# A change to a kernel

A Trainium2 kernel in Tile for eight cores. Each change is traced through the code before it is run; then its result is given, and at the end why.

## The inputs

From the reference program:

~~~python
D_MODEL = 1024
BATCH = 1
SEQ = 256
DEPTH = 2
GRID_W = 64
CTX_LEN = 256
RET_HEADS = 4
RET_QK_HEAD = 128
RET_V_HEAD = 256
RET_QK_WIDTH = RET_HEADS * RET_QK_HEAD
RET_V_WIDTH = RET_HEADS * RET_V_HEAD
CONV_WIDTH = 1024
CONV_TAPS = 3
D_FF = 2816
CHUNK = 128
N_MOD = 9
ROPE_BASE = 10000.0
NORM_EPS = 1e-6
IN_SECTIONS = (RET_QK_WIDTH, RET_V_WIDTH, RET_QK_WIDTH, RET_V_WIDTH, CONV_WIDTH, CONV_WIDTH, CONV_WIDTH, D_MODEL, D_MODEL)
IN_WIDTH = 2 * RET_QK_WIDTH + 2 * RET_V_WIDTH + 3 * CONV_WIDTH + 2 * D_MODEL
KV_WIDTH = RET_QK_WIDTH + RET_V_WIDTH
kernel_name = "hybrid_retention_shortconv_macaron_dit"
_drawn_inputs = setup_float32
def setup_float32(seed: int = 0) -> dict:
    key = jax.random.key(0)
    ks = jax.random.split(key, 20)
    def nrm(k, shape, scale=1.0):
        return jax.random.normal(k, shape, jnp.float32) * scale
    base_decay = jnp.log1p(-jnp.power(2.0, -5.0 - jnp.arange(RET_HEADS, dtype=jnp.float32)))
    return {
        "x": nrm(ks[0], (BATCH, SEQ, D_MODEL)),
        "c": nrm(ks[1], (BATCH, D_MODEL)),
        "ctx": nrm(ks[2], (BATCH, CTX_LEN, D_MODEL)),
        "c_ctx": nrm(ks[3], (D_MODEL,)),
        "norm_w": 1.0 + nrm(ks[4], (DEPTH, 3, D_MODEL), 0.05),
        "w_mod": nrm(ks[5], (DEPTH, D_MODEL, N_MOD * D_MODEL), 0.3 * D_MODEL ** -0.5),
        "b_mod": nrm(ks[6], (DEPTH, N_MOD * D_MODEL), 0.02),
        "ffn1_w_up": nrm(ks[7], (DEPTH, D_MODEL, 2 * D_FF), D_MODEL ** -0.5),
        "ffn1_w_down": nrm(ks[8], (DEPTH, D_FF, D_MODEL), D_FF ** -0.5),
        "w_in": nrm(ks[9], (DEPTH, D_MODEL, IN_WIDTH), D_MODEL ** -0.5),
        "ret_log_decay": base_decay[None, None, :] * (1.0 + nrm(ks[10], (DEPTH, 2, RET_HEADS), 0.05)),
        "conv_w": nrm(ks[11], (DEPTH, CONV_TAPS, CONV_WIDTH), CONV_TAPS ** -0.5),
        "w_ret_out": nrm(ks[12], (DEPTH, RET_V_WIDTH, D_MODEL), RET_V_WIDTH ** -0.5),
        "w_conv_out": nrm(ks[13], (DEPTH, CONV_WIDTH, D_MODEL), CONV_WIDTH ** -0.5),
        "w_out": nrm(ks[14], (DEPTH, D_MODEL, D_MODEL), D_MODEL ** -0.5),
        "ffn2_w_up": nrm(ks[15], (DEPTH, D_MODEL, 2 * D_FF), D_MODEL ** -0.5),
        "ffn2_w_down": nrm(ks[16], (DEPTH, D_FF, D_MODEL), D_FF ** -0.5),
        "final_norm_w": 1.0 + nrm(ks[17], (D_MODEL,), 0.05),
    }
def setup_float32(seed=0):
    import zlib
    import numpy as np
    out = dict(_drawn_inputs(seed))
    spreads = {}
    factors = {'c_ctx': 3.007, 'norm_w': 2.982}
    for name, (base, spread) in spreads.items():
        noise = np.random.default_rng([zlib.crc32(name.encode()), seed]).standard_normal(out[name].shape)
        drawn = base * np.exp(spread * noise) if base else spread * noise
        out[name] = __import__('jax').numpy.asarray(drawn.astype(out[name].dtype))
    for name, factor in factors.items():
        out[name] = (out[name] * factor).astype(out[name].dtype)
    return out
def setup_inputs():
    return {k: jnp.asarray(v).astype(jnp.bfloat16) for k, v in setup_float32(0).items()}
~~~

## The kernel

This version passes the check below.

~~~python
import math
import numpy as np
import concourse.bass as bass
from concourse import mybir
from concourse.kernels.custom_comms import mesh
BF = mybir.dt.bfloat16
F32 = mybir.dt.float32
I32 = mybir.dt.int32
ACT = mybir.ActivationFunctionType
OP = mybir.AluOpType
G8 = [list(range(8))]
P, KT, T, TS = 128, 8, 256, 32
FF = 352
EPS = 1e-6
KSZ = (128, 128, 96)
K4 = ((0, 2), (2, 4), (4, 6), (6, 8))
K8 = tuple((k, k + 1) for k in range(8))
K5 = ((0, 2), (2, 3), (3, 5), (5, 6), (6, 8))
def input_shard_spec():
    ax = ("core_a", "core_b", "hbm")
    return {"x": (None, ax, None), "ctx": (None, ax, None)}
def rope_tables():
    n_freq = 32
    inv = (10000.0 ** (-np.arange(n_freq, dtype=np.float32) / n_freq)).astype(np.float32)
    tok = np.arange(256)
    cos = np.zeros((128, 256), np.float32)
    sin = np.zeros((128, 256), np.float32)
    for blk, pos in ((0, tok // 64), (64, tok % 64)):
        ang = pos[None, :].astype(np.float32) * inv[:, None]
        cos[blk:blk + 32] = np.cos(ang)
        cos[blk + 32:blk + 64] = np.cos(ang)
        sin[blk:blk + 32] = -np.sin(ang)
        sin[blk + 32:blk + 64] = np.sin(ang)
    return cos, sin
def rel_tables():
    j = np.arange(128)[:, None, None]
    rf = np.zeros((2, 128, 4, 128), np.float32)
    rb = np.zeros((2, 128, 4, 128), np.float32)
    mf = np.zeros((2, 128, 4, 128), np.float32)
    mb = np.zeros((2, 128, 4, 128), np.float32)
    for half in range(2):
        i = half * 128 + np.arange(128)[None, None, :]
        jt = np.arange(2)[None, :, None]
        key = jt * 128 + j
        rf[half, :, 0:2] = i + 256 - key
        rb[half, :, 0:2] = 256 - i + key
        mf[half, :, 0:2] = 1.0
        mb[half, :, 0:2] = 1.0
        rf[half, :, 2:4] = np.maximum(i - key, 0)
        rb[half, :, 2:4] = np.maximum(key - i, 0)
        mf[half, :, 2:4] = (i >= key)
        mb[half, :, 2:4] = (key >= i)
    return np.concatenate([rf, rb], 2).reshape(2, 128, 1024), np.concatenate([mf[:, :, 2:], mb[:, :, 2:]], 2).reshape(2, 128, 512)
def kernel(tc, ins, outs):
    nc = tc.nc
    out = outs[0]
    cos_np, sin_np = rope_tables()
    rel_np, msk_np = rel_tables()
    rot_np = np.stack([np.concatenate([cos_np, sin_np, cos_np[:, a:a + 128], sin_np[:, a:a + 128]], 1) for a in (0, 128)])
    rot_d = nc.inline_tensor(rot_np, name="rot_tab")
    rel_d = nc.inline_tensor(np.concatenate([rel_np, msk_np], 2).astype(np.float16), name="rel_tab")
    import ml_dtypes
    eps_hi = float(np.float32(EPS).astype(ml_dtypes.bfloat16))
    eps_lo = float(np.float32(EPS - eps_hi).astype(ml_dtypes.bfloat16))
    perm = np.zeros((128, 128), np.float32)
    for p in range(128):
        perm[p ^ 32, p] = 1.0
    cst = np.concatenate([np.eye(128, dtype=np.float32), perm], 1).astype(ml_dtypes.bfloat16)
    cst_d = nc.inline_tensor(cst, name="cst_tab")
    import contextlib
    with contextlib.ExitStack() as es:
        wp = es.enter_context(tc.sbuf_pool(name="wp", bufs=1))
        cp = es.enter_context(tc.sbuf_pool(name="cp", bufs=1))
        ap = es.enter_context(tc.sbuf_pool(name="ap", bufs=2))
        pA = es.enter_context(tc.psum_pool(name="pA", bufs=5))
        pB = es.enter_context(tc.psum_pool(name="pB", bufs=2))
        es.enter_context(tc.manual_schedule(engines={mybir.EngineType.PE, mybir.EngineType.DVE, mybir.EngineType.Activation}))
        sp_pid = nc.sync.partition_id()
        dv_pid = nc.vector.partition_id()
        sp_h = nc.sync.snap(sp_pid // 2)
        sp_half = nc.sync.snap(sp_pid % 2)
        def ld(dst, src):
            nc.sync.dma_start(out=dst, in_=src)
        warm = cp.tile([128, 8], F32, name="warm")
        nc.vector.memset(warm[:], 0.0)
        cc = cp.tile([18, 128], BF, name="cc")
        ld(cc[0:8, :], ins["c"][0].rearrange("(k p) -> k p", p=128))
        ld(cc[8:16, :], ins["c_ctx"][:].rearrange("(k p) -> k p", p=128))
        bm = [ins["b_mod"][l].rearrange("(t p) -> t p", p=128) for l in range(2)]
        ld(cc[16:18, :], bm[0][bass.ds(sp_pid * 2, 2), :])
        cst_t = cp.tile([128, 256], BF, name="cst_t")
        nc.scalar.dma_start(out=cst_t[:], in_=cst_d[:, :])
        ident = cst_t[:, 0:128]
        permt = cst_t[:, 128:256]
        xin = {}
        for s, nm in (("x", "x"), ("c", "ctx")):
            xin[s] = ap.tile([32, 1024], BF, name="xin_" + s, tag="b4", bufs=8)
            nc.scalar.dma_start(out=xin[s][:], in_=ins[nm][0])
        nc.scalar.activation(warm[:], warm[:], ACT.Silu)
        rot = cp.tile([128, 768], F32, name="rot")
        cos_k, sin_k, cos_q, sin_q = rot[:, 0:256], rot[:, 256:512], rot[:, 512:640], rot[:, 640:768]
        wmA = wp.tile([128, 8, 256], BF, name="wmA", tag="wd", bufs=2)
        wm0 = ins["w_mod"][0].rearrange("(k p) m -> p k m", p=128)
        wm1 = ins["w_mod"][1].rearrange("(k p) m -> p k m", p=128)
        for k in range(0, 8, 4):
            ld(wmA[:, k:k + 4], wm0[:, k:k + 4, bass.ds(sp_pid * 256, 256)])
        st = cp.tile([78, 128], BF, name="st")
        ld(st[0:48, :], ins["norm_w"].rearrange("l i (k p) -> (l i k) p", p=128))
        ld(st[48:56, :], ins["final_norm_w"].rearrange("(k p) -> k p", p=128))
        ld(st[56:62, :], ins["conv_w"].rearrange("l t c -> (l t) c")[:, bass.ds(sp_pid * 128, 128)])
        ld(st[62:69, :], bm[0][bass.ds(sp_pid * 7 + 16, 7), :])
        ld(st[69:78, :], bm[1][bass.ds(sp_pid * 9, 9), :])
        rmt = ap.tile([128, 1536], mybir.dt.float16, name="rmt", tag="b4", bufs=8)
        lgb = cp.tile([128, 4], BF, name="lgb")
        W = {}
        def load_up(l, f):
            wu = wp.tile([128, 2, 8, FF], BF, name="wu", tag="wu", bufs=2)
            src = ins["ffn%d_w_up" % f][l].rearrange("(k p) m -> p k m", p=128)
            for a, b in (K5 if (l, f) == (0, 1) else K8):
                for ab in range(2):
                    ld(wu[:, ab, a:b], src[:, a:b, bass.ds(sp_pid * FF + ab * 2816, FF)])
            W["u", l, f] = wu
        def load_down(l, f):
            wd = wp.tile([128, 3, 1024], BF, name="wd", tag="wd", bufs=2)
            src = ins["ffn%d_w_down" % f][l]
            z = 512 if (l, f) == (0, 1) else 256
            for k in range(3):
                for a in range(0, 1024, z):
                    ld(wd[0:KSZ[k], k, a:a + z], src[bass.ds(sp_pid * FF + k * 128, KSZ[k]), a:a + z])
            W["d", l, f] = wd
        def load_mix(l):
            KM = K8 if l else K5
            src = ins["w_in"][l].rearrange("(k p) m -> p k m", p=128)
            wk = wp.tile([128, 8, 128], BF, name="wk", tag="wk", bufs=2)
            wv = wp.tile([128, 8, 256], BF, name="wv", tag="wv", bufs=2)
            wq = wp.tile([128, 8, 128], BF, name="wq", tag="wq", bufs=2)
            wg = wp.tile([128, 8, 256], BF, name="wg", tag="wg", bufs=2)
            wc = wp.tile([128, 5, 8, 128], BF, name="wc", tag="wc", bufs=2)
            for a, b in KM:
                ld(wk[:, a:b], src[:, a:b, bass.ds(sp_h * 128, 128)])
            for a, b in KM:
                ld(wq[:, a:b], src[:, a:b, bass.ds(sp_h * 128 + 1536, 128)])
            for a, b in KM:
                ld(wv[:, a:b], src[:, a:b, bass.ds(sp_h * 256 + 512, 256)])
            for c in (1, 2, 0):
                for a, b in KM:
                    ld(wc[:, c, a:b], src[:, a:b, bass.ds(sp_pid * 128 + 3072 + c * 1024, 128)])
            for a, b in KM:
                ld(wg[:, a:b], src[:, a:b, bass.ds(sp_h * 256 + 2048, 256)])
            for c in (3, 4):
                for a, b in KM:
                    ld(wc[:, c, a:b], src[:, a:b, bass.ds(sp_pid * 128 + 3072 + c * 1024, 128)])
            wro = wp.tile([128, 8, 128], BF, name="wro", tag="wro", bufs=2)
            wco = wp.tile([128, 8, 128], BF, name="wco", tag="wco", bufs=2)
            for t, n in ((wro, "w_ret_out"), (wco, "w_conv_out")):
                s2 = ins[n][l].rearrange("(k p) m -> p k m", p=128)
                for a, b in KM:
                    ld(t[:, a:b], s2[:, a:b, bass.ds(sp_pid * 128, 128)])
            wo = wp.tile([128, 1024], BF, name="wo", tag="wo", bufs=2)
            for a in (0, 512):
                ld(wo[:, a:a + 512], ins["w_out"][l][bass.ds(sp_pid * 128, 128), a:a + 512])
            W["m", l] = (wk, wv, wq, wg, wc, wro, wco, wo)
        def load_mod(wsrc, n, base):
            w = wp.tile([128, 8, 1152], BF, name="wmB", tag="wmB", bufs=1)
            h = n * 128 // (2 if n == 7 else 3)
            for k in range(8):
                for a in range(0, n * 128, h):
                    ld(w[:, k, a:a + h], wsrc[:, k, bass.ds(sp_pid * (n * 128) + (base + a), h)])
            return w
        load_up(0, 1)
        lsrc = ins["ret_log_decay"].rearrange("l d h -> (l d) h")[:, bass.ds(sp_h, 1)]
        ld(lgb[:].unsqueeze(2), lsrc.partition_broadcast(128))
        for a in range(3):
            ld(rmt[:, a * 512:(a + 1) * 512], rel_d[bass.ds(sp_half, 1), :, a * 512:(a + 1) * 512].rearrange("a p f -> p (a f)"))
        load_down(0, 1)
        wmB = load_mod(wm0, 7, 2048)
        for a in range(3):
            ld(rot[:, a * 256:(a + 1) * 256], rot_d[bass.ds(sp_half, 1), :, a * 256:(a + 1) * 256].rearrange("a p f -> p (a f)"))
        clk = {"t": 0.0}
        def mm(o, w, m, start, stop, n):
            nc.tensor.matmul(o, w, m, start=start, stop=stop)
            clk["t"] += max(n, 64) / 1950.0
        def acc(o, w, y, n, kk=8):
            for k in range(kk):
                mm(o, w(k), y(k), k == 0, k == kk - 1, n)
        pd = pB.tile([128, 512], F32, name="pd", tag="pm", bufs=1)
        wfill = cp.tile([128, 448], BF, name="wfill")
        nc.vector.memset(wfill[:], 0.0)
        turn = {"x": 0, "c": 0}
        def strm(s):
            turn[s] ^= 1
            return s + str(turn[s])
        ones = cp.tile([128, 128], BF, name="ones")
        nc.vector.memset(ones[:], 1.0 / 1024.0)
        ones2 = cp.tile([128, 128], BF, name="ones2")
        nc.vector.memset(ones2[:], 1.0 / 256.0)
        one2 = cp.tile([2, 128], BF, name="one2")
        nc.vector.memset(one2[:], 1.0)
        epsr = cp.tile([2, 128], BF, name="epsr")
        nc.vector.memset(epsr[0:2, :], eps_lo)
        nc.vector.memset(epsr[0:1, :], eps_hi)
        pt = pB.tile([128, 18], BF, name="pt", tag="pb")
        nc.tensor.transpose(pt[:], cc[:], cst_t[0:18, 0:18])
        cT = cp.tile([128, 8, 2], BF, name="cT")
        nc.scalar.activation(cT[:], pt[:, 0:16].rearrange("p (c k) -> p k c", c=2), ACT.Silu)
        vecA = cp.tile([128, 2], F32, name="vecA")
        nc.vector.tensor_copy(vecA[:], pt[:, 16:18])
        xr = {}
        for s in ("x", "c"):
            px = pB.tile([128, 8, 32], BF, name="px", tag="pb")
            for k in range(8):
                nc.tensor.transpose(px[:, k, :], xin[s][:, k * 128:(k + 1) * 128], cst_t[0:32, 0:32])
            xr[s] = cp.tile([128, 8, 32], F32, name="xr_" + s)
            nc.vector.tensor_copy(xr[s][:], px[:])
        def mods(wt, n, bias, name):
            ps = pd[:, 448:448 + n * 2].rearrange("p (t c) -> p t c", c=2)
            for t in range(n):
                for k in range(8):
                    mm(ps[:, t, :], wt[:, k, t * 128:(t + 1) * 128], cT[:, k, :], k == 0, k == 7, 2)
                if t % 3 == 2 and n > 2:
                    yield U(0.0)
            sd = cp.tile([128, n * 2], F32, name="sd_" + name)
            nc.vector.tensor_tensor(sd[:].rearrange("p (t c) -> p t c", c=2), ps, bias.unsqueeze(2).to_broadcast([128, n, 2]), OP.add)
            rv = cp.tile([128, 8, n * 2], F32, name="rv_" + name)
            mesh.tile_mesh_allgather_device(tc, rv[:], sd[:], "R p f -> S p R f", replica_groups=G8, stream="m")
            MV[name] = rv[:].rearrange("p r (t c) -> p (r t) c", c=2)
        MV = {}
        AB = {}
        def derive(l, i, s, mv, base):
            ci = 0 if s == "x" else 1
            sh = mv[:, base:base + 8, ci]
            sc = mv[:, base + 8:base + 16, ci]
            A = cp.tile([128, 8], F32, name="A_%d%d%s" % (l, i, s))
            w = vec[:, (l * 3 + i) * 8:(l * 3 + i) * 8 + 8]
            nc.vector.scalar_tensor_tensor(A[:], sc, 1.0, w, OP.add, OP.mult)
            AB[l, i, s] = (A, sh)
        GT = {}
        def derive_gate(l, i, s, mv, base):
            ci = 0 if s == "x" else 1
            g = cp.tile([128, 8], F32, name="G_%d%d%s" % (l, i, s))
            nc.vector.tensor_scalar(g[:], mv[:, base:base + 8, ci], 0.5, None, OP.mult)
            GT[l, i, s] = g
        def bc_f(a):
            return a.unsqueeze(2).to_broadcast([128, 8, 32])
        def rsqrt(dst, x, n):
            y = ap.tile([128, 128], F32, name="rqy", tag="rqy", bufs=2)
            nc.vector.tensor_scalar(y[:, 0:n].bitcast(I32), x.bitcast(I32), -0.5, float(0x5F375A86), OP.mult, OP.add)
            t = ap.tile([128, 128], F32, name="rqt", tag="rqt", bufs=2)
            for it in range(2):
                nc.vector.scalar_tensor_tensor(t[:, 0:n], x, -0.5, y[:, 0:n], OP.mult, OP.mult)
                nc.vector.tensor_tensor(t[:, 0:n], t[:, 0:n], y[:, 0:n], OP.mult)
                nc.vector.scalar_tensor_tensor(dst if it == 1 else y[:, 0:n], t[:, 0:n], 1.5, y[:, 0:n], OP.add, OP.mult)
        def norm_send(s, A, B, send):
            sq = ap.tile([128, 8, 32], BF, name="sq", tag="sq")
            nc.scalar.activation(sq[:], xr[s][:], ACT.Square)
            xa = ap.tile([128, 8, 32], F32, name="xa", tag="xa_" + s, bufs=1)
            nc.vector.tensor_tensor(xa[:], xr[s][:], bc_f(A), OP.mult)
            yield V(L_SQ)
            ps = pB.tile([128, 32], F32, name="psn", tag="pb")
            for k in range(8):
                mm(ps[:], ones[:], sq[:, k, :], k == 0, False, 32)
            mm(ps[:], one2[:], epsr[:, 0:32], False, True, 32)
            rs = ap.tile([128, 32], F32, name="rs", tag="rs")
            rsqrt(rs[:], ps[:], 32)
            rb = rs[:].unsqueeze(1).to_broadcast([128, 8, 32])
            if B is None:
                nc.vector.tensor_tensor(send, xa[:], rb, OP.mult)
            else:
                nc.vector.tensor_tensor(xa[:], xa[:], rb, OP.mult)
                nc.vector.tensor_tensor(send, xa[:], bc_f(B), OP.add)
        class U(float):
            level = 1
        class V(U):
            level = 0
        L_SQ, L_NORM, L_A2A, L_ACT = 1.4, 5.8, 4.2, 1.1
        Y = {}
        def startup_norm(pt2):
            ps = pB.tile([128, 64], F32, name="psn", tag="pb")
            for j, s in enumerate(("x", "c")):
                sq = ap.tile([128, 8, 32], BF, name="sq", tag="sq")
                nc.scalar.activation(sq[:], xr[s][:], ACT.Square)
                for k in range(8):
                    mm(ps[:, j * 32:(j + 1) * 32], ones[:], sq[:, k, :], k == 0, False, 32)
                mm(ps[:, j * 32:(j + 1) * 32], one2[:], epsr[:, 0:32], False, True, 32)
            nc.tensor.transpose(pt2[:], st[:], cst_t[0:78, 0:78])
            rs = ap.tile([128, 64], F32, name="rs2", tag="rs2", bufs=1)
            rsqrt(rs[:], ps[:], 64)
            return rs
        def startup_send(s, rs):
            derive(0, 0, s, MV["a"], 0)
            A, B = AB[0, 0, s]
            xa = ap.tile([128, 8, 32], F32, name="xa", tag="xa_" + s, bufs=1)
            nc.vector.tensor_tensor(xa[:], xr[s][:], rs.unsqueeze(1).to_broadcast([128, 8, 32]), OP.mult)
            sd = ap.tile([128, 256], BF, name="ysend", tag="ysend")
            nc.vector.tensor_tensor(xa[:], xa[:], bc_f(A[:]), OP.mult)
            nc.vector.tensor_tensor(sd[:].rearrange("p (k t) -> p k t", k=8), xa[:], bc_f(B), OP.add)
            yb = ap.tile([128, 8, 256], BF, name="yb", tag="b4", bufs=8)
            mesh.tile_mesh_allgather_device(tc, yb[:], sd[:], "R p f -> S p R f", replica_groups=G8, stream=strm(s))
            Y[s] = yb[:].rearrange("p r (k t) -> p r k t", k=8)
        def masks():
            lg = cp.tile([128, 4], F32, name="lg")
            nc.vector.tensor_copy(lg[:], lgb[:])
            lns = cp.tile([128, 1], F32, name="lns")
            nc.vector.memset(lns[:], -0.5 * math.log(128.0))
            for l in range(2):
                e = [ap.tile([128, 512], F32, name="dexp%d" % d, tag="mg", bufs=2) for d in range(2)]
                for d in range(2):
                    nc.scalar.activation(e[d][:], rmt[:, d * 512:(d + 1) * 512], ACT.Exp, scale=lg[:, 2 * l + d:2 * l + d + 1], bias=lns[:])
                    nc.vector.tensor_tensor(e[d][:, 256:512], e[d][:, 256:512], rmt[:, 1024 + d * 256:1280 + d * 256], OP.mult)
                dm = cp.tile([128, 512], F32, name="DM%d" % l)
                nc.vector.tensor_tensor(dm[:], e[0][:], e[1][:], OP.add)
                DM.append(dm)
            nc.scalar.activation(warm[:], warm[:], ACT.Silu)
        def norm_gather(s, l, i):
            A, B = AB[l, i, s]
            sd = ap.tile([128, 256], BF, name="ysend", tag="ysend")
            yield from norm_send(s, A[:], B, sd[:].rearrange("p (k t) -> p k t", k=8))
            yb = ap.tile([128, 8, 256], BF, name="yb", tag="b4", bufs=8)
            mesh.tile_mesh_allgather_device(tc, yb[:], sd[:], "R p f -> S p R f", replica_groups=G8, stream=strm(s))
            Y[s] = yb[:].rearrange("p r (k t) -> p r k t", k=8)
            yield L_NORM
        def reduce_update(s, ds, late_gate):
            ar = ap.tile([128, 8, 256], BF, name="ar", tag="b4", bufs=8)
            mesh.tile_mesh_alltoall_device(tc, ar[:], ds[:], replica_groups=G8, stream=strm(s))
            yield V(L_A2A)
            if late_gate is not None:
                yield ("ev", "mod0")
            ps = pB.tile([128, 256], F32, name="pssum", tag="pb")
            acc(ps[:], lambda r: ident, lambda r: ar[:, r, :], 256)
            psv = ps[:].rearrange("p (k t) -> p k t", k=8)
            if late_gate is not None:
                tmp = ap.tile([128, 8, 32], F32, name="tmpu", tag="e1", bufs=8)
                nc.vector.tensor_tensor(tmp[:], psv, bc_f(late_gate()), OP.mult)
                nc.vector.tensor_tensor(xr[s][:], xr[s][:], tmp[:], OP.add)
            else:
                nc.vector.tensor_tensor(xr[s][:], xr[s][:], psv, OP.add)
        def evac_rows(ds, q, ps, gate):
            dst = ds[:].rearrange("p s (m t) -> p s m t", t=32)
            src = ps[:].rearrange("p (m s t) -> p s m t", m=2, s=8)
            if gate is None:
                (nc.scalar.copy if q < 3 else nc.vector.tensor_copy)(dst[:, :, 2 * q:2 * q + 2, :], src)
                return
            for j in range(2):
                m = 2 * q + j
                if q == 3 and j == 0:
                    nc.vector.tensor_scalar(dst[:, :, m, :], src[:, :, j, :], gate[:, m:m + 1], None, OP.mult)
                else:
                    nc.scalar.activation(dst[:, :, m, :], src[:, :, j, :], ACT.Copy, scale=gate[:, m:m + 1])
        def full(ps):
            return ps.rearrange("p (r t) -> p r t", r=8)
        def ffn(s, l, f):
            i = 0 if f == 1 else 2
            y = Y[s]
            wu, wd = W["u", l, f], W["d", l, f]
            hh = ap.tile([128, 3, 256], BF, name="hh", tag="hh")
            for m in range(3):
                z = KSZ[m]
                ps = pA.tile([128, 512], F32, name="psup", tag="pa")
                for ab in range(2):
                    acc(full(ps[0:z, ab * 256:(ab + 1) * 256]), lambda k: wu[:, ab, k, m * 128:m * 128 + z], lambda k: y[:, :, k, :], 256)
                sa = ap.tile([128, 256], F32, name="sa", tag="e1", bufs=8)
                nc.scalar.activation(sa[0:z], ps[0:z, 0:256], ACT.Silu)
                nc.vector.tensor_tensor(hh[0:z, m], sa[0:z], ps[0:z, 256:512], OP.mult)
                yield U(L_ACT) if m == 2 else 0.0
            late = l == 0 and f == 1
            gate = None if late else GT[l, i, s]
            ds = ap.tile([128, 8, 256], BF, name="ds", tag="b4", bufs=8)
            for q in range(4):
                ps = pA.tile([128, 512], F32, name="psdn", tag="pa")
                for j in range(2):
                    mt = 2 * q + j
                    acc(ps[:, j * 256:(j + 1) * 256], lambda k: wd[0:KSZ[k], k, mt * 128:(mt + 1) * 128], lambda k: hh[0:KSZ[k], k], 256, kk=3)
                evac_rows(ds, q, ps, gate)
                if q < 3:
                    yield U(0.0)
            yield from reduce_update(s, ds, (lambda: GT[l, i, s][:]) if late else None)
        KV = {}
        def rope(dst, tb, cos, sin, n):
            pr = pB.tile([128, 256], F32, name="prope", tag="pb")
            mm(pr[:, 0:n], permt, tb, True, True, n)
            t1 = ap.tile([128, 256], F32, name="rt1", tag="e1", bufs=8)
            nc.vector.tensor_tensor(t1[:, 0:n], tb, cos, OP.mult)
            t2 = ap.tile([128, 256], F32, name="rt2", tag="e1", bufs=8)
            nc.vector.tensor_tensor(t2[:, 0:n], pr[:, 0:n], sin, OP.mult)
            nc.vector.tensor_tensor(dst, t1[:, 0:n], t2[:, 0:n], OP.add)
        def proj_k(s, l):
            wk = W["m", l][0]
            y = Y[s]
            ps = pA.tile([128, 512], F32, name="psk", tag="pa")
            acc(full(ps[:, 0:256]), lambda k: wk[:, k], lambda k: y[:, :, k, :], 256)
            kT = ap.tile([128, 256], BF, name="kT", tag="kT_" + s, bufs=1)
            if s == "x":
                kb = ap.tile([128, 256], BF, name="kb", tag="e1", bufs=8)
                nc.scalar.copy(kb[:], ps[:, 0:256])
                return kT, kb
            nc.scalar.copy(kT[:], ps[:, 0:256])
            return kT, None
        def proj_v(s, l):
            wv = W["m", l][1]
            y = Y[s]
            ps = pA.tile([128, 512], F32, name="psv", tag="pa")
            for dt in range(2):
                acc(full(ps[:, dt * 256:(dt + 1) * 256]), lambda k: wv[:, k, dt * 128:(dt + 1) * 128], lambda k: y[:, :, k, :], 256)
            vT = ap.tile([128, 2, 256], BF, name="vT", tag="e1", bufs=8)
            nc.scalar.copy(vT[:].rearrange("p a b -> p (a b)"), ps[:])
            return vT
        def flip_v(s, vT):
            vv = ap.tile([128, 2, 256], BF, name="vv", tag="vv_" + s, bufs=1)
            pv = pB.tile([128, 512], BF, name="pv", tag="pb")
            for tt in range(2):
                for dt in range(2):
                    nc.tensor.transpose(pv[:, tt * 256 + dt * 128:tt * 256 + (dt + 1) * 128], vT[:, dt, tt * 128:(tt + 1) * 128], ident)
                    clk["t"] += 0.07
            nc.scalar.copy(vv[:].rearrange("p a b -> p (a b)"), pv[:])
            return vv
        def ctx_kv(l):
            kT, _ = proj_k("c", l)
            vT = proj_v("c", l)
            yield L_ACT
            KV["c", l] = (kT, flip_v("c", vT))
            EV["kv", l] = clk["t"] + 1.0
        def mixer(s, l):
            y = Y[s]
            wk, wv, wq, wg, wc, wro, wco, wo = W["m", l]
            yh = ap.tile([128, 4, 8, 32], BF, name="yh", tag="yh", bufs=1)
            yf = y.rearrange("p r k t -> p r (k t)")
            nc.vector.tensor_copy(yh[:].rearrange("p r k t -> p r (k t)"), yf[:, bass.ds((dv_pid % 2) * 4, 4), :])
            kT, kb = proj_k(s, l)
            yield 0.0
            vT = proj_v(s, l)
            yield 0.0
            ps = pA.tile([128, 512], F32, name="psq", tag="pa")
            acc(ps[:, 0:128].rearrange("p (r t) -> p r t", r=4), lambda k: wq[:, k], lambda k: yh[:, :, k, :], 128)
            qT = ap.tile([128, 128], BF, name="qT", tag="qT")
            if s == "x":
                rope(kT[:], kb[:], cos_k, sin_k, 256)
                qb = ap.tile([128, 128], BF, name="qb", tag="qb")
                nc.scalar.copy(qb[:], ps[:, 0:128])
            else:
                nc.scalar.copy(qT[:], ps[:, 0:128])
            yield 0.0
            vv = flip_v(s, vT)
            KV[s, l] = (kT, vv)
            if s == "c":
                EV["kv", l] = clk["t"] + 1.0
            psc = pA.tile([128, 512], F32, name="psc", tag="pa")
            for j, c in enumerate((1, 2)):
                acc(full(psc[:, j * 256:(j + 1) * 256]), lambda k: wc[:, c, k], lambda k: y[:, :, k, :], 256)
            if s == "x":
                rope(qT[:], qb[:], cos_q, sin_q, 128)
            cs = ap.tile([128, 256], F32, name="cs", tag="e1", bufs=8)
            nc.scalar.copy(cs[:], psc[:, 0:256])
            u = ap.tile([128, 258], F32, name="u", tag="e1", bufs=8)
            nc.vector.memset(u[:, 0:1], 0.0)
            nc.vector.memset(u[:, 257:258], 0.0)
            nc.vector.tensor_tensor(u[:, 1:257], cs[:], psc[:, 256:512], OP.mult)
            cw = [vec[:, 56 + l * 3 + t:57 + l * 3 + t] for t in range(3)]
            cy = ap.tile([128, 256], F32, name="cy", tag="e1", bufs=8)
            nc.vector.tensor_scalar(cy[:], u[:, 0:256], cw[0], None, OP.mult)
            nc.vector.scalar_tensor_tensor(cy[:], u[:, 1:257], cw[1], cy[:], OP.mult, OP.add)
            nc.vector.scalar_tensor_tensor(cy[:], u[:, 2:258], cw[2], cy[:], OP.mult, OP.add)
            yield 0.0
            psb = pA.tile([128, 512], F32, name="psb", tag="pa")
            acc(full(psb[:, 0:256]), lambda k: wc[:, 0, k], lambda k: y[:, :, k, :], 256)
            csd = ap.tile([128, 256], BF, name="csd", tag="csd")
            nc.vector.tensor_tensor(csd[:], cy[:], psb[:, 0:256], OP.mult)
            cv = ap.tile([128, 8, 256], BF, name="cv", tag="b4", bufs=8)
            mesh.tile_mesh_allgather_device(tc, cv[:], csd[:], "R p f -> S p R f", replica_groups=G8, stream=strm(s))
            yield 0.0
            psg = pA.tile([128, 512], F32, name="psg", tag="pa")
            for dt in range(2):
                acc(psg[:, dt * 128:(dt + 1) * 128].rearrange("p (r t) -> p r t", r=4), lambda k: wg[:, k, dt * 128:(dt + 1) * 128], lambda k: yh[:, :, k, :], 128)
            sg = ap.tile([128, 256], F32, name="sg", tag="e1", bufs=8)
            nc.scalar.activation(sg[:], psg[:, 0:256], ACT.Silu)
            yield 0.0
            if s == "x":
                yield ("ev", ("kv", l))
            keys = ([("c", 0, 0), ("c", 1, 1)] if s == "x" else []) + [(s, 0, 2), (s, 1, 3)]
            j0 = keys[0][2]
            pss = pA.tile([128, 512], F32, name="pss", tag="pa")
            for (ks, jt, slot) in keys:
                mm(pss[:, slot * 128:(slot + 1) * 128], KV[ks, l][0][:, jt * 128:(jt + 1) * 128], qT[:], True, True, 128)
            pT = ap.tile([128, 512], BF, name="pT", tag="pT")
            nc.vector.tensor_tensor(pT[:, j0 * 128:], pss[:, j0 * 128:], DM[l][:, j0 * 128:], OP.mult)
            yield 0.0
            pgt = pA.tile([128, 512], F32, name="pgt", tag="pa")
            acc(full(pgt[:, 0:256]), lambda k: wc[:, 3, k], lambda k: y[:, :, k, :], 256)
            yield 0.0
            pso = pA.tile([128, 512], F32, name="pso", tag="pa")
            for dt in range(2):
                for n, (ks, jt, slot) in enumerate(keys):
                    mm(pso[:, dt * 128:(dt + 1) * 128], KV[ks, l][1][:, jt, dt * 128:(dt + 1) * 128], pT[:, slot * 128:(slot + 1) * 128], n == 0, n == len(keys) - 1, 128)
            osq = ap.tile([128, 256], BF, name="osq", tag="osq")
            nc.scalar.activation(osq[:], pso[:, 0:256], ACT.Square)
            og = ap.tile([128, 256], F32, name="og", tag="e1", bufs=8)
            nc.vector.tensor_tensor(og[:], pso[:, 0:256], sg[:], OP.mult)
            yield V(0.9)
            psn = pB.tile([128, 128], F32, name="psn2", tag="pb")
            for dt in range(2):
                mm(psn[:], ones2[:], osq[:, dt * 128:(dt + 1) * 128], dt == 0, False, 128)
            mm(psn[:], one2[:], epsr[:], False, True, 128)
            ro = ap.tile([128, 128], F32, name="ro", tag="ro")
            rsqrt(ro[:], psn[:], 128)
            osd = ap.tile([128, 256], BF, name="osd", tag="osd")
            nc.vector.tensor_tensor(osd[:].rearrange("p (d t) -> p d t", d=2), og[:].rearrange("p (d t) -> p d t", d=2), ro[:].unsqueeze(1).to_broadcast([128, 2, 128]), OP.mult)
            oa = ap.tile([128, 8, 256], BF, name="oa", tag="b4", bufs=8)
            mesh.tile_mesh_allgather_device(tc, oa[:], osd[:], "R p f -> S p R f", replica_groups=G8, stream=strm(s))
            acc(full(pgt[:, 256:512]), lambda k: wc[:, 4, k], lambda k: y[:, :, k, :], 256)
            gt = ap.tile([128, 512], BF, name="gt", tag="gt_" + s, bufs=1)
            nc.scalar.activation(gt[:], pgt[:], ACT.Tanh, scale=0.5)
            t_o = clk["t"] + 5.0
            yield 0.0
            py = pA.tile([128, 512], F32, name="py", tag="pa")
            acc(py[:, 256:512], lambda k: wco[:, k], lambda k: cv[:, k, :], 256)
            yield V(max(0.0, t_o - clk["t"]))
            oav = oa[:].rearrange("p (h a) (d t) -> p h d a t", a=2, d=2)
            acc(py[:, 0:256].rearrange("p (a t) -> p a t", a=2), lambda k: wro[:, k], lambda k: oav[:, k // 2, k % 2], 256)
            mg = ap.tile([128, 512], F32, name="mg", tag="mg", bufs=2)
            nc.vector.scalar_tensor_tensor(mg[:], gt[:], 1.0, py[:], OP.add, OP.mult)
            mb = ap.tile([128, 256], BF, name="mb", tag="mb")
            nc.vector.tensor_tensor(mb[:], mg[:, 0:256], mg[:, 256:512], OP.add)
            yield V(1.4)
            ds = ap.tile([128, 8, 256], BF, name="ds", tag="b4", bufs=8)
            for q in range(4):
                ps = pA.tile([128, 512], F32, name="pswo", tag="pa")
                for j in range(2):
                    mt = 2 * q + j
                    mm(ps[:, j * 256:(j + 1) * 256], wo[:, mt * 128:(mt + 1) * 128], mb[:], True, True, 256)
                evac_rows(ds, q, ps, GT[l, 1, s])
            yield from reduce_update(s, ds, None)
        EV = {}
        def idle(gap):
            for _ in range(int((gap - 0.5) / 0.5)):
                nc.tensor.matmul(pd[:, 0:448], ident, wfill[:, 0:448], start=True, stop=True)
        def run(gens):
            live = [[r, g, None, getattr(r, "level", 2)] for r, g in gens]
            last = None
            while live:
                best = None
                for n, e in enumerate(live):
                    r = e[0]
                    if e[2] is not None:
                        if e[2] not in EV:
                            continue
                        r = max(r, EV[e[2]])
                    key = (max(r, clk["t"] + 0.15), e[3], e[3] == 2 and e is not last, n)
                    if best is None or key < best[0]:
                        best = (key, e, r)
                assert best is not None, "emission stuck"
                _, e, r = best
                if e[3] == 2:
                    last = e
                if r > clk["t"]:
                    if r - clk["t"] > 1.2:
                        idle(r - clk["t"])
                    clk["t"] = r
                e[2] = None
                try:
                    t00 = clk["t"]; gf = e[1].gi_frame; nm = str(gf.f_locals.get("s")) if gf else ""; v = next(e[1]); print("SEG %6.1f-%6.1f %s wait %s lvl %s" % (t00, clk["t"], nm, v, getattr(v, "level", 2)))
                    e[3] = getattr(v, "level", 2)
                    if isinstance(v, tuple):
                        e[2], e[0] = v[1], clk["t"]
                    else:
                        e[0] = clk["t"] + v
                except StopIteration:
                    live.remove(e)
        DM = []
        for _ in mods(wmA, 2, vecA[:], "a"):
            pass
        pt2 = pB.tile([128, 78], BF, name="pt2", tag="pb")
        rs0 = startup_norm(pt2)
        vec = cp.tile([128, 78], F32, name="vec")
        nc.vector.tensor_copy(vec[:], pt2[:])
        for j, s in enumerate(("x", "c")):
            startup_send(s, rs0[:, j * 32:(j + 1) * 32])
        idle(6.0)
        masks()
        clk["t"] = 12.0
        def mods0():
            yield from mods(wmB, 7, vec[:, 62:69], "b")
            for s in ("x", "c"):
                derive_gate(0, 0, s, MV["b"], 0)
                derive(0, 1, s, MV["b"], 8)
                derive_gate(0, 1, s, MV["b"], 24)
                derive(0, 2, s, MV["b"], 32)
                derive_gate(0, 2, s, MV["b"], 48)
            EV["mod0"] = clk["t"] + 3.0
        def mods1():
            yield from mods(wm1t, 9, vec[:, 69:78], "c")
            for s in ("x", "c"):
                derive(1, 0, s, MV["c"], 0)
                derive(1, 1, s, MV["c"], 24)
                derive_gate(1, 0, s, MV["c"], 16)
            derive_gate(1, 1, "x", MV["c"], 40)
            derive(1, 2, "x", MV["c"], 48)
            derive_gate(1, 2, "x", MV["c"], 64)
            EV["mod1"] = clk["t"] + 3.0
        load_mix(0)
        load_up(0, 2)
        load_down(0, 2)
        wm1t = load_mod(wm1, 9, 0)
        load_up(1, 1)
        load_down(1, 1)
        load_mix(1)
        load_up(1, 2)
        load_down(1, 2)
        def stream(s):
            yield from ffn(s, 0, 1)
            yield from norm_gather(s, 0, 1)
            yield from mixer(s, 0)
            yield from norm_gather(s, 0, 2)
            yield from ffn(s, 0, 2)
            yield ("ev", "mod1")
            yield from norm_gather(s, 1, 0)
            yield from ffn(s, 1, 1)
            yield from norm_gather(s, 1, 1)
            if s == "c":
                yield from ctx_kv(1)
                return
            yield from mixer(s, 1)
            yield from norm_gather(s, 1, 2)
            yield from ffn(s, 1, 2)
        run([(U(24.0), mods0()), (12.0, stream("x")), (12.5, stream("c")), (U(82.0), mods1())])
        yf = ap.tile([128, 8, 32], BF, name="yfin", tag="yfin", bufs=1)
        for _ in norm_send("x", vec[:, 48:56], None, yf[:]):
            pass
        pf = pB.tile([32, 1024], BF, name="pfin", tag="pb")
        for k in range(8):
            nc.tensor.transpose(pf[:, k * 128:(k + 1) * 128], yf[:, k, :], ident)
        fs = ap.tile([32, 1024], BF, name="fs", tag="mg", bufs=2)
        nc.vector.tensor_copy(fs[:], pf[:])
        fa = wp.tile([32, 8, 1024], BF, name="fa", tag="wmB", bufs=1)
        mesh.tile_mesh_allgather_device(tc, fa[:], fs[:], "R p f -> S p R f", replica_groups=G8, stream=strm("x"))
        nc.sync.dma_start(out=out[0].rearrange("(r p) f -> p r f", p=32), in_=fa[:])
~~~

## The check

Each version is built for the chip and then run in the instruction-level simulator with its race detector on. The run must end, and the outputs must be finite and agree with the reference within bounds. A version can fail by a data race, a semaphore race, a deadlock, NaN or inf, wrong values, a read of memory that it has not written, or a refusal by the build. The simulator fills memory that was never written with NaN and refuses most reads of bytes that still belong to an earlier tile. Tile gives a tile its slot at its first write; tiles of one tag take their slots in the order in which the code first writes them, while other ready work may be reordered; a deadlock over slots is found when the kernel is built.

## Change 1, to the kernel above

~~~diff
--- before.py
+++ after.py
@@ -324,7 +324,7 @@
             mesh.tile_mesh_alltoall_device(tc, ar[:], ds[:], replica_groups=G8, stream=strm(s))
             yield V(L_A2A)
             if late_gate is not None:
-                yield ("ev", "mod0")
+                yield ("ev", "mod0", 0)
             ps = pB.tile([128, 256], F32, name="pssum", tag="pb")
             acc(ps[:], lambda r: ident, lambda r: ar[:, r, :], 256)
             psv = ps[:].rearrange("p (k t) -> p k t", k=8)
@@ -422,7 +422,7 @@
         def mixer(s, l):
             y = Y[s]
             wk, wv, wq, wg, wc, wro, wco, wo = W["m", l]
-            yh = ap.tile([128, 4, 8, 32], BF, name="yh", tag="yh", bufs=1)
+            yh = ap.tile([128, 4, 8, 32], BF, name="yh", tag="yh_" + s, bufs=1)
             yf = y.rearrange("p r k t -> p r (k t)")
             nc.vector.tensor_copy(yh[:].rearrange("p r k t -> p r (k t)"), yf[:, bass.ds((dv_pid % 2) * 4, 4), :])
             kT, kb = proj_k(s, l)
@@ -460,21 +460,8 @@
             nc.vector.scalar_tensor_tensor(cy[:], u[:, 1:257], cw[1], cy[:], OP.mult, OP.add)
             nc.vector.scalar_tensor_tensor(cy[:], u[:, 2:258], cw[2], cy[:], OP.mult, OP.add)
             yield 0.0
-            psb = pA.tile([128, 512], F32, name="psb", tag="pa")
-            acc(full(psb[:, 0:256]), lambda k: wc[:, 0, k], lambda k: y[:, :, k, :], 256)
-            csd = ap.tile([128, 256], BF, name="csd", tag="csd")
-            nc.vector.tensor_tensor(csd[:], cy[:], psb[:, 0:256], OP.mult)
-            cv = ap.tile([128, 8, 256], BF, name="cv", tag="b4", bufs=8)
-            mesh.tile_mesh_allgather_device(tc, cv[:], csd[:], "R p f -> S p R f", replica_groups=G8, stream=strm(s))
-            yield 0.0
-            psg = pA.tile([128, 512], F32, name="psg", tag="pa")
-            for dt in range(2):
-                acc(psg[:, dt * 128:(dt + 1) * 128].rearrange("p (r t) -> p r t", r=4), lambda k: wg[:, k, dt * 128:(dt + 1) * 128], lambda k: yh[:, :, k, :], 128)
-            sg = ap.tile([128, 256], F32, name="sg", tag="e1", bufs=8)
-            nc.scalar.activation(sg[:], psg[:, 0:256], ACT.Silu)
-            yield 0.0
             if s == "x":
-                yield ("ev", ("kv", l))
+                yield ("ev", ("kv", l), 1)
             keys = ([("c", 0, 0), ("c", 1, 1)] if s == "x" else []) + [(s, 0, 2), (s, 1, 3)]
             j0 = keys[0][2]
             pss = pA.tile([128, 512], F32, name="pss", tag="pa")
@@ -482,10 +469,13 @@
                 mm(pss[:, slot * 128:(slot + 1) * 128], KV[ks, l][0][:, jt * 128:(jt + 1) * 128], qT[:], True, True, 128)
             pT = ap.tile([128, 512], BF, name="pT", tag="pT")
             nc.vector.tensor_tensor(pT[:, j0 * 128:], pss[:, j0 * 128:], DM[l][:, j0 * 128:], OP.mult)
-            yield 0.0
-            pgt = pA.tile([128, 512], F32, name="pgt", tag="pa")
-            acc(full(pgt[:, 0:256]), lambda k: wc[:, 3, k], lambda k: y[:, :, k, :], 256)
-            yield 0.0
+            yield U(0.0)
+            psg = pA.tile([128, 512], F32, name="psg", tag="pa")
+            for dt in range(2):
+                acc(psg[:, dt * 128:(dt + 1) * 128].rearrange("p (r t) -> p r t", r=4), lambda k: wg[:, k, dt * 128:(dt + 1) * 128], lambda k: yh[:, :, k, :], 128)
+            sg = ap.tile([128, 256], F32, name="sg", tag="e1", bufs=8)
+            nc.scalar.activation(sg[:], psg[:, 0:256], ACT.Silu)
+            yield U(0.0)
             pso = pA.tile([128, 512], F32, name="pso", tag="pa")
             for dt in range(2):
                 for n, (ks, jt, slot) in enumerate(keys):
@@ -494,7 +484,13 @@
             nc.scalar.activation(osq[:], pso[:, 0:256], ACT.Square)
             og = ap.tile([128, 256], F32, name="og", tag="e1", bufs=8)
             nc.vector.tensor_tensor(og[:], pso[:, 0:256], sg[:], OP.mult)
-            yield V(0.9)
+            psb = pA.tile([128, 512], F32, name="psb", tag="pa")
+            acc(full(psb[:, 0:256]), lambda k: wc[:, 0, k], lambda k: y[:, :, k, :], 256)
+            csd = ap.tile([128, 256], BF, name="csd", tag="csd")
+            nc.vector.tensor_tensor(csd[:], cy[:], psb[:, 0:256], OP.mult)
+            cv = ap.tile([128, 8, 256], BF, name="cv", tag="b4", bufs=8)
+            mesh.tile_mesh_allgather_device(tc, cv[:], csd[:], "R p f -> S p R f", replica_groups=G8, stream=strm(s))
+            yield V(0.2)
             psn = pB.tile([128, 128], F32, name="psn2", tag="pb")
             for dt in range(2):
                 mm(psn[:], ones2[:], osq[:, dt * 128:(dt + 1) * 128], dt == 0, False, 128)
@@ -505,10 +501,13 @@
             nc.vector.tensor_tensor(osd[:].rearrange("p (d t) -> p d t", d=2), og[:].rearrange("p (d t) -> p d t", d=2), ro[:].unsqueeze(1).to_broadcast([128, 2, 128]), OP.mult)
             oa = ap.tile([128, 8, 256], BF, name="oa", tag="b4", bufs=8)
             mesh.tile_mesh_allgather_device(tc, oa[:], osd[:], "R p f -> S p R f", replica_groups=G8, stream=strm(s))
-            acc(full(pgt[:, 256:512]), lambda k: wc[:, 4, k], lambda k: y[:, :, k, :], 256)
+            t_o = clk["t"] + 5.0
+            yield 0.0
+            pgt = pA.tile([128, 512], F32, name="pgt", tag="pa")
+            for j in range(2):
+                acc(full(pgt[:, j * 256:(j + 1) * 256]), lambda k: wc[:, 3 + j, k], lambda k: y[:, :, k, :], 256)
             gt = ap.tile([128, 512], BF, name="gt", tag="gt_" + s, bufs=1)
             nc.scalar.activation(gt[:], pgt[:], ACT.Tanh, scale=0.5)
-            t_o = clk["t"] + 5.0
             yield 0.0
             py = pA.tile([128, 512], F32, name="py", tag="pa")
             acc(py[:, 256:512], lambda k: wco[:, k], lambda k: cv[:, k, :], 256)
@@ -559,7 +558,7 @@
                     t00 = clk["t"]; gf = e[1].gi_frame; nm = str(gf.f_locals.get("s")) if gf else ""; v = next(e[1]); print("SEG %6.1f-%6.1f %s wait %s lvl %s" % (t00, clk["t"], nm, v, getattr(v, "level", 2)))
                     e[3] = getattr(v, "level", 2)
                     if isinstance(v, tuple):
-                        e[2], e[0] = v[1], clk["t"]
+                        e[2], e[0], e[3] = v[1], clk["t"], v[2]
                     else:
                         e[0] = clk["t"] + v
                 except StopIteration:
@@ -610,7 +609,7 @@
             yield from mixer(s, 0)
             yield from norm_gather(s, 0, 2)
             yield from ffn(s, 0, 2)
-            yield ("ev", "mod1")
+            yield ("ev", "mod1", 0)
             yield from norm_gather(s, 1, 0)
             yield from ffn(s, 1, 1)
             yield from norm_gather(s, 1, 1)
~~~

### Trace

1. The hunks, in order.
 a. `reduce_update`: the event tuple becomes `("ev", "mod0", 0)`.
 b. `mixer`: `yh` moves from tag "yh" to "yh_x"/"yh_c", one buffer each, 4·8·32·2 = 2048 B per slot.
 c. After `cy`, the `psb`/`csd`/`cv` block and the `psg`/`sg` block leave. The kv tuple gains a third field, 1.
 d. After `pT`, the first half of `pgt` leaves and the `psg`/`sg` block arrives. The yields become U.
 e. After `og`, `psb`/`csd`/`cv` arrive, followed by `yield V(0.2)`.
 f. After `oa`, `t_o` is set, a yield is added, and `pgt` computes both halves in one segment.
 g. `run` takes the level from `v[2]`.
 h. The mod1 tuple gains 0.

2. Tuples. `e[2], e[0], e[3] = v[1], clk["t"], v[2]` needs three fields on every yielded tuple. The printed yields of tuples are mod0, `("kv", l)` and mod1, and each now has three. For kv, `v[1]` is `("kv", 0)` or `("kv", 1)`, the same key that `EV["kv", l]` writes. The line `e[3] = getattr(v, "level", 2)` runs first and gives 2, then is overwritten by 0, 1 or 0. The print places `v` inside a larger tuple, so `%s` formats it as one item. No index error arises.

3. Can emission stick? x waits for `("kv", 0)`, set by c in `mixer` right after `flip_v`, before c's own `psc`. c does not yield a kv event, because of `if s == "x"`. In layer 1, `ctx_kv(1)` sets it and depends on nothing from x. mod0 and mod1 are set by `mods0` and `mods1`, which wait on no event. A waiting entry whose key is absent is skipped with `continue`, so a higher priority for it cannot starve the others.

4. Names. In the new order, `sg` is written before `og` reads it; `cy` and `psb` precede `csd`; `csd` precedes the gather into `cv`; `cv` precedes `py[:, 256:512]`. `gt` follows both halves of `pgt` and precedes `mg`. `t_o` is set one segment earlier and is read in `V(max(0.0, t_o - clk["t"]))`. With j = 0, 1, `wc[:, 3 + j, k]` takes sections 3 and 4 into columns 0:256 and 256:512, the same layout as before. The product `gt` with `py` therefore still pairs the retention gate with the `wro` half and the convolution gate with the `wco` half.

5. `yh`. The wg products now come after x's kv wait, while c's `yh` copy must precede c's kv signal. With one shared slot, would c's copy on VectorE wait for x's `psg`, which is emitted after c's signal? It would, but `tag="yh_" + s` separates the two. x's layer 1 copy into "yh_x" comes after x's layer 0 `psg` reads in the same generator, so it needs no later release.

6. Tag "e1", 8 slots. `cy` now lives from the convolution segment through the kv wait until `csd`. In exchange `sg` is no longer held across that wait. Peak by hand: x holds `cy`, later also `sg`; `og` is written and read within the tail. c meanwhile holds `vT` between its v segment and `flip_v`, then `cs`, `u`, `cy` in one segment, after which only `cy` remains. The worst overlap is x with `cy`, `sg`, `og` and c with `cs`, `u`, `cy`, which is 6. In the x projection segment, `rt1`, `rt2`, `cs`, `u`, `cy` are 5, plus at most c's `vT` or a `tmpu`/`sa`.
 Could the slots be handed out strictly by turn, so that c's eighth later tile waits for x's `cy`? Tile takes a slot from the pool of free ones, and up to 7 other tiles fit beside a held `cy`. The earlier order held `sg` across the same wait, with the same count of one tile per stream.

7. Tag "b4", 8 slots of 4096 B. In the mixer a stream holds `yb`, `cv`, `oa`, with `yb` ending at `pgt`. `oa` was also written before the last `yb` read in the earlier order. Then `cv` and `oa` end at `py`, before `ds` is written. `ds` and `ar` make two. Two streams reach 6. `rmt` ends in `masks()` and the `xin` tiles at their transposes. No write waits on a later instruction.

8. PSUM. Banks: pA 5, "pm" 1, "pb" 2, total 8. The old `pgt` stayed allocated over three yields; the new one lives in one segment. `psg`, `pss`, `pso` and `psb` are each evacuated in their segment. Only `py` crosses a yield, so at most 2 of 5 are held. `pgt`'s two column groups run one after the other: the second start clears the bank's written-bits after the first has finished, and as the Trainium skill's PSUM page says, only bits are cleared and not data. `psg` likewise runs dt = 0 to its end before dt = 1. ScalarE's `osq` and VectorE's `og` both read the `pso` bank; Tile serializes a same-bank pair within a tensor.

9. Other shared rings with two buffers: `pT` is held over the `psg` segment, one per stream, 2 in all. `qT` ends at `pss`, `csd` at its gather, `osq` at `psn2`, and there are at most two of each at once. `kT_c`/`vv_c` are rewritten in `ctx_kv(1)`, behind c's norm, FFN and mod1 wait. x's reads of them come two short segments after the kv signal, at level 1, so they are emitted far earlier.

10. Collectives. `strm` toggles per stream; the order is still `yb`, `cv`, `oa`, all-to-all. `cv` and `oa` get opposite parities as before. The all-to-all, with `cv`'s parity, depends on `py`, which reads `cv`; `oa` depends through `pso` on `yb`. Every core emits one common order. The helper's body is not shown, but the sequence per stream and its data dependences are the same.

11. Space. wp: 110592 B. cp: about 14.5 KB. ap with the second `yh`: about 73 KB. The total is near 198 KB of about 208 KiB usable, so 2048 B more fits unless hidden helper buffers take about 15 KB.

12. Operands: `og` and `csd` each take one PSUM input and one SBUF input on VectorE, both starting at partition 0. Gathers write SBUF.

13. Forecast: it passes. The riskiest access is the long-lived `cy` read by `csd` after the kv wait; the 8 buffers of "e1" with a peak of 6 close it, and `tag="yh_" + s` closes the related cycle. The remaining risk is a slot deadlock under an interleaving of the two streams not followed here.

Verdict before the run: it passes the check (chance of passing: 85 in 100).

### Result

The version passed the check.

## Why change 1 passed

A near version deadlocked:

~~~text
concourse.bass_interp.DeadlockException: Deadlock detected!
Tile yh_1110 (needed by I-1111, InstTensorCopy from kernel.py::427) is waiting for a slot of tag 'yh' (without tag= or offset=, a tile's tag is its name) of pool 'ap' (bufs=1); all of that tag's slots are held by yh_984.
Tile wu_595 (needed by I-596, InstDMACopy from kernel.py::83) is waiting for a slot of tag 'wu' (without tag= or offset=, a tile's tag is its name) of pool 'wp' (bufs=2); all of that tag's slots are held by wu_412, wu_467.
If the tiles on a line above must be live at the same time, raise bufs= for their tag or give some of them another tag.
[cut]
~~~

From that version to this one:

~~~diff
--- before.py
+++ after.py
@@ -423,5 +423,5 @@
             y = Y[s]
             wk, wv, wq, wg, wc, wro, wco, wo = W["m", l]
-            yh = ap.tile([128, 4, 8, 32], BF, name="yh", tag="yh", bufs=1)
+            yh = ap.tile([128, 4, 8, 32], BF, name="yh", tag="yh_" + s, bufs=1)
             yf = y.rearrange("p r k t -> p r (k t)")
             nc.vector.tensor_copy(yh[:].rearrange("p r k t -> p r (k t)"), yf[:, bass.ds((dv_pid % 2) * 4, 4), :])
~~~

The riskiest place is `yh`. Change 1 moves the `psg` matmuls, the last readers of `yh`, below `yield ("ev", ("kv", l), 1)`. So in layer 0 x's last read of `yh` is emitted only after c's `EV["kv", 0]`, which c sets after emitting its own `yh` copy and the `psq` matmuls that read that copy.

With one shared slot this closes a ring. c's copy waits for x to release the slot; x's release needs x's `psg`; on TensorE x's `psg` stands behind c's `psq`, which needs c's copy. The rule comes from the message: a tile waits while its tag's slots are all held. The near version's message names that wait: `yh_1110`, needed by an InstTensorCopy, waits for tag 'yh' (bufs=1), held by `yh_984`. Likely `yh_984` is x's tile and `yh_1110` is c's; the message does not name the streams. The `wu_595` line is likely a weight load queued behind the stopped work.

`tag="yh_" + s` is the only line that differs. It gives each stream its own slot, so c's copy never waits for x's `psg`. In the kernel before the change, `psg` stood before the kv yield, so x's last read of `yh` did not depend on c.

On a chip. No chip run of this version is shown, and a pass in the simulator leaves that open.

The trace in hindsight. Step 5 decided it: it asks whether c's copy would wait on x's later `psg`, and closes with `tag="yh_" + s`. It leaves the ring's last link, c's `psq` ahead on TensorE, unstated.

Step 6, "the same count of one tile per stream", is false for c: only x yields kv, so x alone holds a tile across that wait, `sg` before and `cy` now. Step 8, "over three yields", is false: the old `pgt` crossed two, `yield 0.0` and `yield V(0.9)`.

Step 6 also leaves `kb` and x's own `vT` out of the "e1" list, and its "Tile takes a slot from the pool of free ones" was not taken from a printed line. Step 10 rests on the helper's left-out body. The space sums recount correctly. The pass settles the slot-deadlock doubt of step 13 for this emission order.

To carry over. When a change moves a tile's last read behind an event that another stream raises, and `manual_schedule` fixes the order on the engines, check whether that stream must first write a tile of the same tag; with one buffer, split the tag per stream, add slots, or keep the last read ahead of the event.
